# A change to a kernel

A Trainium2 kernel in raw Bass. Each change is traced through the code before it is run; then its result is given, and at the end why.

## The inputs

From the reference program:

~~~python
D_MODEL = 1024
BATCH = 1
SEQ = 256
DEPTH = 2
GRID_W = 64
CTX_LEN = 256
NORM_EPS = 1e-6
ROPE_BASE = 10000.0
DEEPNORM_ALPHA = (2.0 * DEPTH) ** 0.25
DEEPNORM_BETA = (8.0 * DEPTH) ** -0.25
MLA_HEADS = 8
MLA_Q_LORA = 256
MLA_KV_LORA = 128
MLA_NOPE = 64
MLA_ROPE = 32
MLA_V = 64
MLA_SCALE = (MLA_NOPE + MLA_ROPE) ** -0.5
DN_HEADS = 8
DN_HEAD_DIM = 64
DN_WIDTH = DN_HEADS * DN_HEAD_DIM
DN_CONV = 5
DN_CHUNK = 64
GQA_HEADS = 8
GQA_KV_HEADS = 2
GQA_GROUP = GQA_HEADS // GQA_KV_HEADS
GQA_HEAD_DIM = 64
GQA_SCALE = GQA_HEAD_DIM ** -0.5
WINDOW = 128
Q_BLOCK = 128
N_EXPERTS = 64
TOP_K = 8
N_GROUPS = 8
TOPK_GROUPS = 4
EXPERT_DIM = 256
SHARED_DIM = 256
ROUTED_SCALE = 2.5
EXPERT_BLOCK = 128
IN_SIZES = (MLA_Q_LORA, MLA_KV_LORA, MLA_ROPE,
            3 * DN_WIDTH, 2 * DN_HEADS, 2 * DN_HEADS, DN_WIDTH,
            GQA_HEADS * GQA_HEAD_DIM, GQA_KV_HEADS * GQA_HEAD_DIM, GQA_KV_HEADS * GQA_HEAD_DIM,
            3 * D_MODEL)
D_IN = sum(IN_SIZES)
~~~

The reference program's inputs, by name, type and shape:

~~~text
x: float32 [1, 256, 1024]
c: float32 [1, 1024]
ctx: float32 [1, 256, 1024]
c_ctx: float32 [1024]
w_ada: float32 [2, 1024, 6144]
b_ada: float32 [2, 6144]
w_in: float32 [2, 1024, 6336]
mla_q_norm: float32 [2, 256]
mla_kv_norm: float32 [2, 128]
w_uq: float32 [2, 256, 768]
w_ukv: float32 [2, 128, 1024]
dn_conv: float32 [2, 5, 1536]
dn_a_log: float32 [2, 2, 8]
dn_dt_bias: float32 [2, 2, 8]
dn_norm: float32 [2, 64]
gqa_sink: float32 [2, 8]
w_o_mla: float32 [2, 512, 1024]
w_o_dn: float32 [2, 512, 1024]
w_o_gqa: float32 [2, 512, 1024]
w_out: float32 [2, 1024, 1024]
ln1_g: float32 [2, 1024]
ln1_b: float32 [2, 1024]
w_router: float32 [2, 1024, 64]
router_bias: float32 [2, 64]
w_exp_gate: float32 [2, 64, 1024, 256]
w_exp_up: float32 [2, 64, 1024, 256]
w_exp_down: float32 [2, 64, 256, 1024]
w_sh_gate: float32 [2, 1024, 256]
w_sh_up: float32 [2, 1024, 256]
w_sh_down: float32 [2, 256, 1024]
ln2_g: float32 [2, 1024]
ln2_b: float32 [2, 1024]
~~~

## The kernel

This version passes the check below. Parts that the changes do not touch are left out, as marked.

~~~python
from contextlib import ExitStack
import numpy as np
import concourse.bass as bass
from concourse import mybir
F32 = mybir.dt.float32
I32 = mybir.dt.int32
ALU = mybir.AluOpType
ACT = mybir.ActivationFunctionType
AX = mybir.AxisListType
P = 128
D = 1024
KT = D // P
DEPTH = 2
SEG = 256
T = 2 * SEG
NT = T // P
# ... lines 17 to 30 left out
NE, TOPK, NG, TOPG = 64, 8, 8, 4
FE = 256
# ... lines 33 to 38 left out
FAR = 1 << 14
# ... lines 40 to 73 left out
        for f, nm in ((np.cos, "cos"), (np.sin, "sin")):
# ... lines 75 to 96 left out
        self.eng, self.sem, self.n = eng, sem, 0
    def add(self, ins):
        ins.then_inc(self.sem, 1)
        self.n += 1
    def sync(self):
        self.eng.wait_ge(self.sem, self.n)
    def run(self, ins):
        self.add(ins)
        self.sync()
def trunk(nc, a, out, depth=DEPTH):
    with ExitStack() as ctx:
# ... lines 108 to 111 left out
        def sem(name):
            if name not in taken:
                taken[name] = shared[len(taken)]
            return taken[name]
        def own_sem(name):
            return ctx.enter_context(nc.semaphore(name))
        X = sb("X", [P, NT, D])
        UT = sb("UT", [P, KT, T])
        CB = sb("CB", [P, NCONST])
        BIG = sb("BIG", [P, 27904 + 3 * 4096])
# ... lines 122 to 130 left out
        PS = ctx.enter_context(nc.psum_tensor("PS", [P, 8, 512], F32))
# ... lines 132 to 135 left out
        def cst(name):
            o, n = CAT[name]
            return CB[:, o:o + n]
        ident = cst("ident")
        def ar(off, *dims):
            n = int(np.prod(dims))
            v = AR[:, off:off + n]
            if len(dims) == 1:
                return v
            names = "abcde"[:len(dims)]
            return v.rearrange(f"p ({' '.join(names)}) -> p {' '.join(names)}", **{c: k for c, k in zip(names[1:], dims[1:])})
# ... lines 147 to 155 left out
        s_dve = own_sem("s_dve_chain")
# ... lines 157 to 227 left out
        def stage_mod():
            s_c, s_cs, s_ps, s_ev, s_st = (sem(f"s_mod_{x}") for x in ("c", "cs", "ps", "ev", "st"))
# ... lines 230 to 261 left out
        def stage_u(l, t0):
            nm = "s_u0_"
            s_m, s_u, s_tp, s_te, s_t1 = (sem(nm + x) for x in ("m", "u", "tp", "te", "t1"))
            mb, u, tmp = ar(B0 + 10240, 2, 2, D), ar(B0, 2, D), ar(B0 + 2048, 2, D)
            tiles = list(range(t0, NT))
# ... lines 267 to 338 left out
        O_MLA, O_GQA, _ = OT
# ... lines 340 to 344 left out
        def stage_mla(l, t0):
            s_g, s_ms, s_rt, s_cn, s_tp, s_te, s_pj, s_pe_, s_rq, s_kk, s_hp, s_he = (
# ... lines 347 to 491 left out
        def stage_attend(l, gqa, t0):
            nm = f"s_at{int(gqa)}_"
            s_sc, s_mx, s_ex, s_es, s_p, s_t, s_pt, s_pv, s_o = (sem(nm + x) for x in ("sc", "mx", "ex", "es", "p", "t", "pt", "pv", "o"))
# ... lines 495 to 513 left out
            def pe(e):
                def scores(s):
                    t, hp = steps[s]
# ... lines 517 to 544 left out
                def values(s):
                    t, hp = steps[s]
# ... lines 547 to 573 left out
            def act(e, ch):
                for s in range(n + late + 1):
# ... lines 576 to 596 left out
                    if p >= 0:
                        t, hp = steps[p]
                        e.wait_ge(s_pv, 2 * p + 2)
                        e.activation(dst[:, hp, t * P:(t + 1) * P], PS[:, 6, 0:P], ACT.Copy).then_inc(s_o, 1)
# ... lines 601 to 604 left out
            def sp_after(e):
                if l == 0 and gqa:
                    e.wait_ge(s_ae, len(ADA_LATER))
                    for part in parts:
                        ada_store(e, *part, s_ab)
                    e.wait_ge(s_ab, 96 * len(parts))
            def dve(e, ch):
                if gqa:
                    ch.run(e.tensor_scalar(nsink, sink, -1.0, None, ALU.mult))
                for s in range(n + 1):
                    if s < n:
                        t, hp = steps[s]
                        nk = keys(s)
                        for j in range(2):
                            i = 2 * s + j
                            e.wait_ge(s_sc, i + 1)
# ... lines 621 to 625 left out
                        if gqa:
                            ch.sync()
                            ch.run(e.tensor_tensor(pair(nmx, s), pair(nmx, s), nsink[:, 2 * hp:2 * hp + 2], ALU.min))
                            e.tensor_tensor(pair(ds, s), pair(nmx, s), sink[:, 2 * hp:2 * hp + 2], ALU.add).then_inc(s_mx, 1)
# ... lines 630 to 669 left out
        def stage_dn_prep(l, t0):
            nm = f"s_dp_"
            s_w, s_zp, s_xc, s_cv, s_sl, s_tp, s_te, s_cw, s_ab, s_sq, s_ss, s_rt, s_sc, s_nrm, s_nrp, s_qp, s_qe, s_g, s_gp, s_ga, s_gb, s_gz, s_rv, s_bg, s_dz, s_m, s_cd, s_df, s_e = (
                sem(nm + x) for x in ("w", "zp", "xc", "cv", "sl", "tp", "te", "cw", "ab", "sq", "ss", "rt", "sc", "nrm", "nrp", "qp", "qe", "g", "gp", "ga", "gb", "gz", "rv", "bg", "dz", "m", "cd", "df", "e"))
# ... lines 674 to 685 left out
            def act(e, ch):
# ... lines 687 to 699 left out
                def scalars():
                    e.wait_ge(s_gp, 1)
# ... lines 702 to 725 left out
                for m in range(12 + 2):
                    if m >= 2:
                        i = m - 2
                        e.wait_ge(s_tp, i + 1)
                        e.activation(DT[:, :, i * P:(i + 1) * P], PS[:, 2 + i % 2, :].rearrange("p (t c) -> p t c", t=NT), ACT.Copy).then_inc(s_te, 1)
# ... lines 731 to 744 left out
                    if m == 12:
                        for i in range(2 * NT):
# ... lines 747 to 749 left out
                            e.activation(dst[:, :, t * P:(t + 1) * P], PS[:, 4 + i % 2, :].rearrange("p (j q) -> p j q", j=4), ACT.Copy).then_inc(s_qe, 1)
                    if 1 <= m <= 12:
                        i = m - 1
                        e.wait_ge(s_cv, i + 1)
                        e.activation(YC[:, i % 2], YC[:, i % 2], ACT.Silu).then_inc(s_sl, 1)
                    if m < 12:
# ... lines 756 to 760 left out
                        e.activation(XC[:, m % 2, :, 2:2 + SEG], PS[:, m % 2, :].rearrange("p (s n) -> p s n", s=2), ACT.Copy).then_inc(s_xc, 1)
            def dve(e, ch):
# ... lines 763 to 792 left out
                def sums(t):
                    e.wait_ge(s_sq, t + 1)
                    e.tensor_reduce(ss[:, t, :], sq[:, t % 2, :].rearrange("p (h n) -> p h n", n=HD), AX.X, ALU.add).then_inc(s_ss, 1)
                def norms():
# ... lines 797 to 799 left out
                    e.sem_inc(s_sc, 1)
# ... lines 801 to 833 left out
            def pe(e):
# ... lines 835 to 840 left out
                def scalars():
# ... lines 842 to 848 left out
                    x.then_inc(s_gp, 1)
                def decays():
                    e.wait_ge(s_m, 1)
# ... lines 852 to 894 left out
            def pool(e, ch):
                e.wait_ge(s_zp, 4)
                e.wait_ge(s_g, 2)
                tri = cst("tri").rearrange("p (a b n) -> p a b n", a=1, b=1).broadcast_to([P, 2, 4, CH])
                for u in range(2):
                    m = e.tensor_tensor(DD[:, :, u], per_parity(g2[:, u, 0]), tri, ALU.mult)
                m.then_inc(s_m, 1)
                eye = cst("eye").rearrange("p (o a w) -> p o a w", o=1, w=2)
                ch.run(e.tensor_copy(odd(W0), eye[:, :, :, 1].broadcast_to([P, 2 * H, CH // 2])))
                e.wait_ge(s_bg, 1)
                for to, of in ((begs, beg), (egcs, egc)):
                    for d in range(2):
                        ch.run(e.tensor_copy(to[half(0), :, d], of[half(0), d]))
                        ch.run(e.tensor_copy(to[half(1), :, d], of[half(1), 1 - d]))
                e.wait_ge(s_dz, 1)
                for u in range(2):
                    e.wait_ge(s_e, u + 1)
                    ch.add(e.tensor_tensor(A0[:, :, u], DD[:, :, u], per_parity(beta[:, u, 0]), ALU.mult))
                ch.sync()
                first = cst("nlvl0").rearrange("p (o n) -> p o n", o=1).broadcast_to([P, 2 * H, CH // 2])
                e.tensor_tensor(even(W0), even(A0), first, ALU.mult)
                e.wait_ge(s_sc, 1)
                for t in range(2, NT):
                    qk = DT[:, t, 0:D].rearrange("p (h n) -> p h n", n=HD)
                    e.tensor_tensor(qk, qk, ss[:, t, :].rearrange("p (h o) -> p h o", o=1).broadcast_to([P, 16, HD]), ALU.mult).then_inc(s_nrp, 1)
# ... lines 920 to 924 left out
        def stage_dn_scan(l, t0):
            nm = f"s_ds_"
            (s_m, s_gc, s_df, s_e, s_fa, s_fm, s_dt, s_kk, s_kq, s_qk, s_a, s_n, s_n0, s_jm, s_vk, s_vb, s_kg, s_tk, s_tq,
             s_ws, s_t, s_wt, s_vn, s_kv, s_o1, s_o2, s_S, s_od, s_S2) = (sem(nm + x) for x in (
                 "m", "gc", "df", "e", "fa", "fm", "dt", "kk", "kq", "qk", "a", "n", "n0", "jm", "vk", "vb", "kg", "tk", "tq",
                 "ws", "t", "wt", "vn", "kv", "o1", "o2", "S", "od", "S2"))
            s_r, s_tr, s_tc, s_x, s_xm, s_y = ([sem(f"{nm}{x}{g}") for g in range(2)] for x in ("r", "tr", "tc", "x", "xm", "y"))
# ... lines 932 to 949 left out
            TT = spare(1024, 2, 2, 4, CH)
# ... lines 951 to 993 left out
            def pe(e):
                rev, blk = cst("rev"), cst("blk")
                quads = [(u, c, c if u == 0 else 1 - c) for u in range(2) for c in range(2)]
                def decays(s):
                    e.wait_ge(s_m, s + 1)
# ... lines 999 to 1043 left out
                def level_y(s, v, g):
                    e.wait_ge(s_xm[g], 5 * s + v)
                    e.wait_ge(s_tc[g], 5 * s + v)
                    W = W0 if v == 1 else TT
# ... lines 1048 to 1139 left out
            def act(e, ch):
# ... lines 1141 to 1157 left out
                def other_half(s, v):
                    for g in range(2):
# ... lines 1160 to 1165 left out
                        W = W0 if v == 1 else TT
# ... lines 1167 to 1169 left out
                def v_new(s, k):
                    e.wait_ge(s_wt, 2 * s + k + 1)
                    e.activation(VN, steps(0), ACT.Copy).then_inc(s_vn, 1)
                e.sem_inc(s_e, 2)
                turned_keys(0)
                for s in range(n):
# ... lines 1176 to 1187 left out
                    e.activation(VK.rearrange("p t h n -> p t (h n)"), PS[:, RT:RT + 2, :], ACT.Copy).then_inc(s_vk, 1)
# ... lines 1189 to 1197 left out
            def dve(e, ch):
# ... lines 1199 to 1202 left out
                def gram_tiles(s):
# ... lines 1204 to 1213 left out
                    e.tensor_tensor(w, w, over_heads(first(cst("eye"), 0).rearrange("p a b -> p (a b)"), 2 * H), ALU.add).then_inc(s_n0, 1)
# ... lines 1215 to 1220 left out
                def level_xm(s, v, g):
                    e.wait_ge(s_x[g], 5 * s + v)
                    e.tensor_tensor(flat(XM[:, g]), of_set(XY[g], 0), over_heads(cst(f"lvl{v}")), ALU.mult).then_inc(s_xm[g], 1)
# ... lines 1224 to 1299 left out
            def pool(e, ch):
                def decay_columns(s):
                    for u in range(2):
                        m = e.tensor_tensor(DD[:, :, u], per_parity(g2[:, u, s]), cst("tri").rearrange("p (a b n) -> p a b n", a=1, b=1).broadcast_to([P, 2, 4, CH]), ALU.mult)
                    m.then_inc(s_m, 1)
# ... lines 1305 to 1307 left out
                def first_factors(s):
# ... lines 1309 to 1312 left out
                    e.tensor_tensor(firsts(every(W0), 0), firsts(every(A[s % 2]), 0), over_heads(cst("nlvl0"), 2 * H), ALU.mult).then_inc(s_fm, 1)
                def query_factors(s):
                    if s in outs:
                        if s - 2 in outs:
                            e.wait_ge(s_o2, 4 * (s - 1 - outs[0]))
                        e.tensor_tensor(every(QKD[s % 2]), every(DD), over_heads(cst("tri"), 2 * H), ALU.mult).then_inc(s_dt, 1)
# ... lines 1319 to 1336 left out
                e.sem_inc(s_m, 1)
# ... lines 1338 to 1360 left out
        def stage_dn_out(l, t0):
            s_nw, s_sum, s_sq, s_ss, s_rt, s_z, s_o, s_tp, s_te = (sem(f"s_do_{x}") for x in ("nw", "sum", "sq", "ss", "rt", "z", "o", "tp", "te"))
# ... lines 1363 to 1367 left out
            tiles = range(t0, NT)
            nt = len(tiles)
            def act(e, ch):
                e.dma_start(nw, a["dn_norm"][l:l + 1, :].broadcast_to([P, HD])).then_inc(s_nw, 16)
                e.activation(zs[:, t0:NT], DZ[:, t0:NT], ACT.Silu).then_inc(s_z, 1)
# ... lines 1373 to 1378 left out
                for i, t in enumerate(tiles):
                    e.wait_ge(s_tp, i + 1)
                    e.activation(O_DN[:, :, t * P:(t + 1) * P], PS[:, 4 + i % 2, :].rearrange("p (j q) -> p j q", j=4), ACT.Copy).then_inc(s_te, 1)
# ... lines 1382 to 1430 left out
        def stage_merge(l, t0):
            nm = f"s_mg_"
            s_gp, s_sg, s_op, s_tm, s_mt, s_ld, s_yp, s_ye, s_var, s_std, s_nx, s_next, s_t1, s_u, s_tp, s_te = (
                sem(nm + x) for x in ("gp", "sg", "op", "tm", "mt", "ld", "yp", "ye", "var", "std", "nx", "next", "t1", "u", "tp", "te"))
            s_ud = [sem(f"{nm}ud{i}") for i in range(2)]
# ... lines 1436 to 1443 left out
            tiles = range(t0, NT)
            nt = len(tiles)
            src = (O_MLA, O_DN, O_GQA)
            def pe(e):
                for b in range(3):
                    for mt in range(KT):
# ... lines 1450 to 1453 left out
                        if i >= 2:
                            e.wait_ge(s_sg, i - 1)
                        for k in range(KT):
                            m = e.matmul(PS[:, i % 2, n0:T], w[:, k, (mt % 4) * P:(mt % 4 + 1) * P], UT[:, k, n0:T], start=k == 0, stop=k == KT - 1)
                        m.then_inc(s_gp, 1)
                        if mt % 4 == 3:
                            e.wait_ge(s_gp, i + 1)
# ... lines 1461 to 1476 left out
                for ti in range(nt + 1):
                    if ti < nt:
                        t = tiles[ti]
                        for c in range(2):
# ... lines 1481 to 1483 left out
                            if i >= 4:
                                e.wait_ge(s_ye, i - 3)
                            for k in range(KT):
                                m = e.matmul(PS[:, 4 + i % 4, :], MT[:, k, t * P:(t + 1) * P], w[c][:, k, :], start=k == 0, stop=k == KT - 1)
                            m.then_inc(s_yp, 1)
                    if ti == nt:
                        e.wait_ge(s_yp, 2 * nt)
# ... lines 1491 to 1502 left out
            def act(e, ch):
# ... lines 1504 to 1506 left out
                for i in range(3 * KT):
                    e.wait_ge(s_gp, i + 1)
                    if i >= KT:
                        e.wait_ge(s_tm, i - KT + 1)
                    e.activation(SGb[:, i % KT, n0:T], PS[:, i % 2, n0:T], ACT.Sigmoid).then_inc(s_sg, 1)
                e.wait_ge(s_op, 3 * KT)
                modulation(e, l, (3, 4), mb, s_next, range(t0 // 2, 2))
                for i, t in enumerate(tiles):
# ... lines 1515 to 1517 left out
                    for g in range(2):
                        e.wait_ge(s_tp, 2 * i + g + 1)
                        e.activation(UT[:, 4 * g:4 * g + 4, t * P:(t + 1) * P],
                                     PS[:, (2 * i + g) % 4, :].rearrange("p (k q) -> p k q", k=4), ACT.Copy).then_inc(s_te, 1)
                for q in range(2):
                    e.wait_ge(s_ud[q], 8 * nt)
            def dve(e, ch):
                for i in range(3 * KT):
                    mt = i % KT
                    e.wait_ge(s_op, i + 1)
                    e.wait_ge(s_sg, i + 1)
# ... lines 1529 to 1531 left out
                    e.tensor_tensor(o, SGb[:, mt, n0:T], PS[:, 2 + i % 2, n0:T], ALU.mult).then_inc(s_tm, 1)
                e.wait_ge(s_ld, 64 if t0 == 0 else 48)
                e.wait_ge(s_next, 64 if t0 == 0 else 32)
                for ti, t in enumerate(tiles):
                    for c in range(2):
                        i = 2 * ti + c
                        e.wait_ge(s_yp, i + 1)
                        o = slice(c * 512, (c + 1) * 512)
                        e.tensor_tensor(ty[:, i % 2, :], PS[:, 4 + i % 4, :], GM[:, t // 2, 0, o], ALU.mult).then_inc(s_ye, 1)
                        e.wait_ge(s_ye, i + 1)
# ... lines 1542 to 1546 left out
                    e.wait_ge(s_t1, ti + 1)
                    if ti >= 2:
                        e.wait_ge(s_tp, 2 * (ti - 1))
                        e.wait_ge(s_ud[ti % 2], 16 * (ti // 2))
                    e.tensor_tensor(u[:, ti % 2, :], tmp[:, ti % 2, :], mb[:, t // 2, 0, :], ALU.add).then_inc(s_u, 1)
            def pool(e, ch):
                for i in range(KT, 3 * KT):
                    e.wait_ge(s_tm, i + 1)
                    if i >= 2 * KT:
                        e.wait_ge(s_mt, i - 2 * KT + 1)
                    mt = i % KT
                    e.tensor_tensor(MT[:, mt, n0:T], MT[:, mt, n0:T], TM[:, i % 2, n0:T], ALU.add).then_inc(s_mt, 1)
            return dict(act=act, pe=pe, dve=dve, pool=pool)
        FS = ar(0, NT, D)
        R0 = 4096
        DEST = ar(R0, NT, NE)
        RV = ar(R0 + 256, NT, NE)
        WK = sm(1000, TOPK, NT)
        M0 = R0 + 512
        XG = ar(M0, 2, 512)
# ... lines 1567 to 1574 stand in the diff
            SC, SEL, MK, W, EQ, CUM, RM, TMP = (ar(Q0 + 256 * i, NT, NE) for i in range(8))
            PR = ar(Q0 + 2048, NT, NG, NG)
            PE_ = ar(Q0 + 2304, NT, NG, NG)
            M8 = ar(Q0 + 2560, NT, NG, 8)
            BIAS = ar(Q0 + 2816, NE)
            CNT, NBK, CB_, T64 = (ar(Q0 + 2880 + 64 * i, NE) for i in range(4))
# ... lines 1581 to 1586 stand in the diff
            be, over, v1, v2, CATOT = (sm(268 + i, 1) for i in range(5))
            NA, CA = (ar(Q0 + 4736 + 64 * i, NE) for i in range(2))
            PLA, PLB = (ar(Q0 + 4864 + 80 * i, NBASE) for i in range(2))
            def tb(v, n):
                return v.rearrange("p (o n) -> p o n", o=1).broadcast_to([P, nt, n])
            def act(e, ch):
                e.dma_start(BIAS, a["router_bias"][l:l + 1, :].broadcast_to([P, NE])).then_inc(s_b, 16)
                e.wait_ge(s_lg, 1)
# ... lines 1595 to 1613 stand in the diff
                    for k in range(KT):
                        m = e.matmul(PS[:, 0, t * NE:(t + 1) * NE], UT[:, k, t * P:(t + 1) * P], w[:, k, :], start=k == 0, stop=k == KT - 1)
                m.then_inc(s_lg, 1)
                e.wait_ge(s_lg, 1)
                e.sem_inc(s_wfree, 1)
                landed(e, ("shgu", l))
                landed(e, ("shd", l))
                wg, wu = slot(("shgu", l), 0, KT, FE), slot(("shgu", l), KT * FE, KT, FE)
                wd = slot(("shd", l), 0, 2, D)
                for i in range(nt + 1):
# ... lines 1624 to 1634 stand in the diff
                        if j >= 1:
                            e.wait_ge(s_he, j)
# ... lines 1637 to 1650 stand in the diff
                                e.wait_ge(s_ye, 2 * j + c - 1)
                            for k in range(2):
                                m = e.matmul(PS[:, 6 + c, :], HTs[:, j % 2, k, :], wd[:, k, c * 512:(c + 1) * 512], start=k == 0, stop=k == 1)
# ... lines 1654 to 1666 stand in the diff
                for t in tiles:
                    for g in range(NG):
# ... lines 1669 to 1676 stand in the diff
                ch.add(e.tensor_tensor(PR[:, R], gj, gi, ALU.is_gt))
                ch.run(e.tensor_tensor(PE_[:, R], gj, gi, ALU.is_equal))
                ch.run(e.tensor_tensor(PE_[:, R], PE_[:, R], low, ALU.mult))
                ch.run(e.tensor_tensor(PR[:, R], PR[:, R], PE_[:, R], ALU.add))
                ch.run(e.tensor_reduce(RK[:, R], PR[:, R], AX.X, ALU.add))
                ch.run(e.tensor_scalar(GMK[:, R], RK[:, R], float(TOPG), None, ALU.is_lt))
                ch.run(e.tensor_scalar(RK[:, R], GMK[:, R], 1.0, -MASKED, ALU.subtract, ALU.mult))
                def grp(v):
                    return v.rearrange("p t (g o) -> p t g o", o=1).broadcast_to([P, nt, NG, 8])
# ... lines 1686 to 1692 left out
                ch.add(e.tensor_tensor(MK[:, R], SEL[:, R], thr, ALU.is_gt))
                ch.run(e.tensor_tensor(EQ[:, R], SEL[:, R], thr, ALU.is_equal))
                ch.run(e.tensor_reduce(NGT[:, R], MK[:, R], AX.X, ALU.add))
                ch.run(e.tensor_scalar(NGT[:, R], NGT[:, R], -1.0, float(TOPK), ALU.mult, ALU.add))
                ones = cst("ones")[:, 0:NE]
                for t in tiles:
                    ch.add(e.tensor_tensor_scan(CUM[:, t, :], ones, EQ[:, t, :], 0.0, ALU.mult, ALU.add))
                ch.sync()
                ch.run(e.tensor_tensor(CUM[:, R], CUM[:, R], NGT[:, R].rearrange("p (t o) -> p t o", o=1).broadcast_to([P, nt, NE]), ALU.is_le))
# ... lines 1702 to 1727 stand in the diff
                for b in range(1, nt * P // CAP):
                    ch.run(e.scalar_tensor_tensor(out=NBK, in0=CNT, scalar=float(b * CAP), in1=NBK, op0=ALU.is_gt, op1=ALU.add))
                pos = PS[:, 1, t0 * NE:NT * NE].rearrange("p (t n) -> p t n", t=nt)
                if t0:
                    ch.run(e.tensor_tensor_scan(CB_, ones, NBK, 0.0, ALU.mult, ALU.add))
                    ch.run(e.tensor_tensor(T64, CB_, NBK, ALU.subtract))
                    ch.run(e.tensor_scalar(T64, T64, float(CAP), 1.0, ALU.mult, ALU.add))
                    ch.run(e.tensor_tensor(DEST[:, R], pos, tb(T64, NE), ALU.add))
# ... lines 1736 to 1741 stand in the diff
                else:
                    ch.run(e.tensor_scalar(NA, CNT, float(CAP), None, ALU.is_gt))
                    for m in range(2, T // (2 * CAP) + 1):
                        ch.run(e.scalar_tensor_tensor(out=NA, in0=CNT, scalar=float((2 * m - 1) * CAP), in1=NA, op0=ALU.is_gt, op1=ALU.add))
                    ch.run(e.scalar_tensor_tensor(out=NBK, in0=NA, scalar=-2.0, in1=NBK, op0=ALU.mult, op1=ALU.add))
                    ch.add(e.tensor_tensor_scan(CA, ones, NA, 0.0, ALU.mult, ALU.add))
                    ch.run(e.tensor_tensor_scan(CB_, ones, NBK, 0.0, ALU.mult, ALU.add))
                    ch.run(e.tensor_copy(CATOT, CA[:, NE - 1:NE]))
                    ch.run(e.tensor_tensor(be, CA[:, NE - 1:NE], CB_[:, NE - 1:NE], ALU.add))
# ... lines 1751 to 1755 left out
                    ch.run(e.tensor_scalar(T64, CB_, cst("rowid"), None, ALU.is_le))
                    ch.run(e.tensor_reduce(be, T64, AX.X, ALU.add))
                    ch.add(e.tensor_scalar(BEI[:, 1:2], be, float(NE - 1), None, ALU.min))
                    ch.run(e.tensor_tensor(v1, cst("rowid"), over, ALU.add))
                    ch.run(e.tensor_scalar(T64, CB_, v1, None, ALU.is_le))
                    ch.run(e.tensor_reduce(v2, T64, AX.X, ALU.add))
                    ch.run(e.tensor_scalar(T64, CA, cst("rowid"), None, ALU.is_le))
                    ch.run(e.tensor_reduce(v1, T64, AX.X, ALU.add))
                    ch.run(e.tensor_tensor(v2, v2, v1, ALU.subtract))
# ... lines 1765 to 1770 stand in the diff
                    ch.add(e.tensor_tensor(CA, CA, NA, ALU.subtract))
                    ch.run(e.tensor_scalar(NA, NA, 2.0 * CAP, None, ALU.mult))
                    ch.run(e.tensor_scalar(CA, CA, 2.0 * CAP, 1.0, ALU.mult, ALU.add))
                    ch.add(e.tensor_tensor(DEST[:, R], pos, tb(CA, NE), ALU.add))
                    ch.run(e.tensor_tensor(TMP[:, R], pos, tb(NA, NE), ALU.is_ge))
                    ch.run(e.tensor_tensor(TMP[:, R], TMP[:, R], tb(T64, NE), ALU.mult))
                    ch.run(e.tensor_tensor(DEST[:, R], DEST[:, R], TMP[:, R], ALU.add))
                    places = BASE.rearrange("p (n b) -> p n b", b=3)
                    tb_ = cst("iota")[:, 0:NBASE]
                    ch.run(e.tensor_scalar(be, over, float(CAP), float(AFTER_A), ALU.mult, ALU.add))
                    ch.add(e.tensor_scalar(places[:, :, 2], tb_, float(CAP), float(AFTER_A), ALU.mult, ALU.add))
                    ch.add(e.tensor_scalar(places[:, :, 0], tb_, 2.0 * CAP, None, ALU.mult))
                    ch.add(e.tensor_scalar(places[:, :, 1], tb_, 2.0 * CAP, float(CAP), ALU.mult, ALU.add))
                    ch.add(e.tensor_scalar(PLB, tb_, -float(CAP), be, ALU.mult, ALU.add))
                    ch.run(e.tensor_scalar(PLA, tb_, CATOT, None, ALU.is_ge))
                    ch.run(e.tensor_tensor(PLB, PLB, PLA, ALU.mult))
                    ch.run(e.tensor_tensor(places[:, :, 0], places[:, :, 0], PLB, ALU.add))
                    ch.run(e.scalar_tensor_tensor(out=places[:, :, 1], in0=PLA, scalar=-float(8 * AFTER_A), in1=places[:, :, 1], op0=ALU.mult, op1=ALU.add))
# ... lines 1789 to 1797 stand in the diff
            return (2, 1, 2, 1) if t0 == 0 else (1, 1, 1, 1)
        def stage_experts(l, t0):
            m_ = moe[l] = {k: [sem(f"s_moe_{k}{q}") for q in range(2)] for k in MOE} | moe_dma[l]
            s_own = sem("s_moe_own")
            s_tick = sem("s_moe_tick")
            m_["wl"] = [sem(f"s_moe_wl{i}") for i in range(SLOTS)]
            tiles = range(t0, NT)
            XT = ar(M0 + 1024, 2, 4, P)
            HB = ar(M0 + 2048, 2, FE)[half(1)]
            SGL = ar(M0 + 2560, 2, FE)[half(1)]
# ... lines 1808 to 1814 left out
            W = expert_slots()
# ... lines 1816 to 1825 left out
            def gather(e, b):
                q, col = b % 2, b % nb
                e.indirect_dma_start(out=XG[:, q, :], out_offset=None, in_=u_d.rearrange("t (h n) -> (t h) n", h=2),
                                     in_offset=bass.IndirectOffsetOnAxis(ap=IXG[:, col:col + 1], axis=0),
                                     bounds_check=2 * T - 1, oob_is_err=False).then_inc(s("xg", q), 16)
            def scatter(e, q):
                e.indirect_dma_start(out=y_d.rearrange("t (h n) -> (t h) n", h=2), out_offset=bass.IndirectOffsetOnAxis(ap=IXS[:, q:q + 1], axis=0),
                                     in_=YB[:, q, :], in_offset=None,
                                     bounds_check=2 * TOPK * T - 1, oob_is_err=False).then_inc(s("sc", q), 16)
            def pool(e, ch):
                e.wait_ge(s_own, 4)
                for q in range(2):
                    scatter(e, q)
                for b in range(3):
                    e.wait_ge(s("ixd", b % 2), upto(0, b))
                    if b == 2:
                        e.wait_ge(s("tr", 0), 1)
                    gather(e, b)
                with e.Fori(0, pairs(e)) as i:
                    for b in range(nb + 1):
                        if b < nb:
                            e.wait_ge(s("ixd", 1 - b % 2), upto(i, b + 3))
                            e.sem_inc(s_tick, 1)
                            gather(e, b + 3)
                        if b:
                            e.wait_ge(s("ye", 1 - b % 2), upto(i, b - 1, 2))
                            e.sem_inc(s_tick, 1)
                            scatter(e, 1 - b % 2)
# ... lines 1854 to 1862 left out
            def rows_of_slots(e, q):
                e.matmul(PS[:, 7, CAP:CAP + 1], ROWS[used, q], cst("first32")[used], start=True, stop=True).then_inc(s("ixp", q), 1)
            def down(e, i, b):
                q, sl = b % 2, slot_of[b]
                e.wait_ge(s("hte", q), upto(i, b))
                e.wait_ge(s("ye", q), upto(i, b))
# ... lines 1869 to 1917 left out
            def act(e, ch):
                def turned_rows(q):
                    e.activation(XT[:, q], PS[:, q, :].rearrange("p (k n) -> p k n", k=4), ACT.Copy).then_inc(s("xt", q), 1)
                def both_halves(q):
                    e.activation(ROWS[used, q], PS[used, 7, 0:CAP].rearrange("p (o n) -> p o n", o=1).broadcast_to([32 * len(tiles), 2, CAP]), ACT.Copy).then_inc(s("re", q), 1)
# ... lines 1923 to 1929 left out
                with e.Fori(0, pairs(e)) as i:
                    for b in range(nb):
# ... lines 1932 to 1934 left out
                        e.activation(SGL[:, q, :], PS[half(0), 2 + q, 0:FE], ACT.Silu).then_inc(s("sg", q), 1)
# ... lines 1936 to 1943 left out
                        e.activation(HT[:, q], PS[:, 4, 0:P].rearrange("p (k n) -> p k n", k=2), ACT.Copy).then_inc(s("hte", q), 1)
                n = pairs(e)
                for q in range(2):
                    e.wait_ge(s("xg", q), upto(n, 2 - q) * 16)
                    ch.run(e.activation(LAST, ident[:, 0:1], ACT.Copy))
                    e.wait_ge(s("sc", q), upto(n, 0) * 16)
                    ch.run(e.activation(LAST, ident[:, 0:1], ACT.Copy))
            def dve(e, ch):
                def one_hot(q, blk, sl, turn, own, used=None):
# ... lines 1953 to 1955 left out
                    e.tensor_tensor(DC[:, t0:NT].rearrange("p (t o) -> p t o", o=1), DEST[:, t0:NT, bass.ds(x, 1)],
                                    base[:, bass.ds(blk, 1)].rearrange("p (t o) -> p t o", o=1).broadcast_to([P, len(tiles), 1]), ALU.subtract).then_inc(s_own, 1)
                    e.tensor_copy(RC[:, t0:NT].rearrange("p (t o) -> p t o", o=1), RV[:, t0:NT, bass.ds(x, 1)]).then_inc(s_own, 1)
# ... lines 1959 to 1962 left out
                def indices(b, own):
                    q, col = b % 2, b % nb
                    e.tensor_scalar(IXV[:, col:col + 1], PS[:, 7, CAP:CAP + 1], cst("halfid"), None, ALU.add).then_inc(s_own, 1)
                    e.wait_ge(s_own, own + 1)
                    e.tensor_scalar(IXG[:, col:col + 1], IXV[:, col:col + 1], 2 * FAR | (2 * T - 1), None, ALU.bitwise_and).then_inc(s("ixd", q), 1)
                def results(i, b, own):
                    q = b % 2
                    e.wait_ge(s("y", q), upto(i, b, nb // 2 + 1))
                    e.wait_ge(s("sc", q), upto(i, b) * 16)
                    e.tensor_copy(IXS[:, q:q + 1], IXV[:, b:b + 1]).then_inc(s_own, 1)
                    e.wait_ge(s_own, own + 1)
                    e.tensor_copy(YB[:, q, :], PS[:, 5 + q, :]).then_inc(s("ye", q), 1)
                for q in range(2):
                    for x in ("h", "ye"):
                        e.sem_inc(s(x, q), 1)
                    e.memset(IXS[:, q:q + 1], 2 * FAR).then_inc(s_own, 1)
# ... lines 1979 to 1983 left out
                with e.Fori(0, pairs(e)) as i:
                    for b in range(nb):
# ... lines 1986 to 1988 left out
                        e.wait_ge(s("sg", q), upto(i, b))
                        e.wait_ge(s("ht", q), upto(i, b))
                        e.tensor_tensor(HB[:, q, :], SGL[:, q, :], PS[half(1), 2 + q, 0:FE], ALU.mult).then_inc(s("h", q), 1)
# ... lines 1992 to 1999 left out
        def load_experts(sp, l, done):
            m_ = moe[l]
            W = expert_slots()
# ... lines 2003 to 2006 left out
            with sp.Fori(0, n) as i:
                for sl in range(SLOTS):
# ... lines 2009 to 2014 left out
                    sp.dma_start(W[:, sl, 4096:6144], a["w_exp_down"][l, bass.ds(x, 1)].rearrange("o (p k) n -> p (o k n)", k=2)).then_inc(m_["wl"][sl], 16)
        def stage_combine(l, t0):
            more = l < depth - 1
            nm = f"s_cb_"
            s_ld, s_dg, s_sm, s_dn, s_ad, s_var, s_std, s_x, s_t1, s_u, s_tp, s_te, s_out = (
                sem(nm + x) for x in ("ld", "dg", "sm", "dn", "ad", "var", "std", "x", "t1", "u", "tp", "te", "out"))
            NB, KB = 4, 2
            s_yr = [sem(f"{nm}yr{i}") for i in range(NB)]
# ... lines 2023 to 2029 left out
            tiles = range(t0, NT)
            nt = len(tiles)
# ... lines 2032 to 2035 left out
            def act(e, ch):
                def load(i):
# ... lines 2038 to 2042 left out
                    e.dma_start(YR[:, i % NB], y_d.rearrange("(k t) d -> t k d", k=TOPK)[t * P:(t + 1) * P, k:k + KB, :]).then_inc(s_yr[i % NB], 16)
# ... lines 2044 to 2057 left out
                for i, t in enumerate(tiles):
# ... lines 2059 to 2063 left out
                    if more:
                        for g in range(2):
                            e.wait_ge(s_tp, 2 * i + g + 1)
                            e.activation(UT[:, 4 * g:4 * g + 4, t * P:(t + 1) * P],
                                         PS[:, (2 * i + g) % 4, :].rearrange("p (k q) -> p k q", k=4), ACT.Copy).then_inc(s_te, 1)
                    else:
                        e.wait_ge(s_x, i + 1)
                        e.dma_start(out[0, (t - 2) * P:(t - 1) * P, :], X[:, t, :]).then_inc(s_out, 16)
                if not more:
                    e.wait_ge(s_out, 16 * nt)
# ... lines 2074 to 2099 left out
            def dve(e, ch):
                def first(i):
                    t = tiles[i]
                    loaded(e, i * per)
                    e.scalar_tensor_tensor(out=FS[:, t, :], in0=YR[:, i * per % NB, 0, :], scalar=WK[:, 0, t:t + 1], in1=FS[:, t, :], op0=ALU.mult, op1=ALU.add).then_inc(s_dn, 1)
# ... lines 2105 to 2174 left out
        def run_sync(sp, n):
            nonlocal ended
            if n == 0:
                send(sp, 3)
                for i in range(4):
                    sp.dma_start(X[:, i, :], (a["ctx"][0], a["x"][0])[i // 2][(i % 2) * P:(i % 2 + 1) * P, :]).then_inc(s_const, 16)
# ... lines 2181 to 2237 left out
~~~

## The check

Each version is built for the chip and then run in the instruction-level simulator with its race detector on. The run must end, and the outputs must be finite and agree with the reference within bounds. A version can fail by a data race, a semaphore race, a deadlock, NaN or inf, wrong values, a read of memory that it has not written, or a refusal by the build. The simulator fills memory that was never written with NaN and refuses most reads of bytes that still belong to an earlier tile. The race detector takes semaphore waits and drains, with what follows from them, as order. Queue order serves between TensorE's matmuls and transposes, except in the row-tile case below; on another engine it does not order a compute instruction's write after an earlier compute instruction's read, whatever the distance. It also counts as data races, when nothing orders them, two engines on one PSUM bank and 32-partition quadrant, reads included; two matmuls from different row tiles of one tiling mode into one bank and quadrant; and two Pool instructions in which different Q7 cores both read or both write the same 16 partitions, the cores being counted from each operand's start partition. A wait on an engine's compute instruction covers its earlier compute instructions. Most reads of SBUF or PSUM bytes last written under another tensor's name are refused, padding included.

## Change 1, to the kernel above

~~~diff
--- before.py
+++ after.py
@@ -1567,8 +1567,8 @@
         BASE = ar(M0 + 7300, NBASE * 3)
         def stage_route(l, t0):
             nm = f"s_ro_"
-            s_b, s_lg, s_sc, s_m, s_ct, s_ti, s_be, s_gp, s_sg, s_h, s_hp, s_he, s_yp, s_ye, s_cs = (
-                sem(nm + x) for x in ("b", "lg", "sc", "m", "ct", "ti", "be", "gp", "sg", "h", "hp", "he", "yp", "ye", "cs"))
+            s_b, s_lg, s_sc, s_m, s_ct, s_bi, s_be, s_gp, s_sg, s_h, s_hp, s_he, s_yp, s_ye = (
+                sem(nm + x) for x in ("b", "lg", "sc", "m", "ct", "bi", "be", "gp", "sg", "h", "hp", "he", "yp", "ye"))
             tiles = range(t0, NT)
             nt = len(tiles)
             Q0 = M0 + 2048
@@ -1581,6 +1581,7 @@
             HS = ar(Q0 + 3200, 2, FE)
             SGs = ar(Q0 + 3712, 2, FE)
             HTs = ar(Q0 + 4224, 2, 2, P)
+            UPs = ar(Q0 + 5056, 2, FE)
             GS, RK, GMK = (sm(128 + 32 * i, NT, NG) for i in range(3))
             V8, NGT, SUM = sm(224, NT, 8), sm(256, NT), sm(260, NT)
             n64 = sm(264, 1)
@@ -1595,19 +1596,37 @@
                 e.activation(SC[:, t0:NT], PS[:, 0, t0 * NE:NT * NE].rearrange("p (t n) -> p t n", t=nt), ACT.Sigmoid).then_inc(s_sc, 1)
                 for i in range(nt):
                     e.wait_ge(s_gp, i + 1)
-                    e.activation(SGs[:, i % 2], PS[:, 2 + i % 2, 0:FE], ACT.Silu).then_inc(s_sg, 1)
+                    if i >= 2:
+                        e.wait_ge(s_h, i - 1)
+                    e.activation(SGs[:, i % 2], PS[:, 2 + i % 2, 0:FE], ACT.Silu)
+                    e.activation(UPs[:, i % 2], PS[:, 2 + i % 2, FE:2 * FE], ACT.Copy).then_inc(s_sg, 1)
                     e.wait_ge(s_hp, i + 1)
                     e.activation(HTs[:, i % 2], PS[:, 4, 0:256].rearrange("p (k q) -> p k q", k=2), ACT.Copy).then_inc(s_he, 1)
                     for c in range(2):
                         e.wait_ge(s_yp, 2 * i + c + 1)
                         e.activation(FS[:, t0 + i, c * 512:(c + 1) * 512], PS[:, 6 + c, :], ACT.Copy).then_inc(s_ye, 1)
-                e.wait_ge(s_ti, 1)
+            def sp_after(e):
+                e.wait_ge(s_bi, 1)
                 nl = 2 if t0 == 0 else 1
                 e.dma_start(blk_d[0:nl * P].rearrange("(p c) o -> p (c o)", c=nl), BEI[:, 0:nl]).then_inc(s_be, 16)
                 e.wait_ge(s_be, 16)
                 e.dma_start(EXPERT[:, 0:nl * P], blk_d[0:nl * P].rearrange("p o -> o p")).then_inc(s_be, 16)
                 e.wait_ge(s_be, 32)
+            def pool(e, ch):
+                for i in range(nt):
+                    e.wait_ge(s_sg, i + 1)
+                    if i >= 2:
+                        e.wait_ge(s_hp, i - 1)
+                    e.tensor_tensor(HS[:, i % 2], SGs[:, i % 2], UPs[:, i % 2], ALU.mult).then_inc(s_h, 1)
             def pe(e):
+                def counts():
+                    e.wait_ge(s_m, 1)
+                    for t in tiles:
+                        for t2 in range(t0, t + 1):
+                            m = e.matmul(PS[:, 1, t * NE:(t + 1) * NE], cst("ones" if t2 < t else "before"), MK[:, t2, :], start=t2 == t0, stop=t2 == t)
+                    for t in tiles:
+                        m = e.matmul(PS[:, 1, 256:256 + NE], cst("ones"), MK[:, t, :], start=t == t0, stop=t == NT - 1)
+                    m.then_inc(s_ct, 1)
                 landed(e, ("router", l))
                 w = slot(("router", l), 0, KT, NE)
                 for t in tiles:
@@ -1624,11 +1643,13 @@
                     if i < nt:
                         t = t0 + i
                         if i >= 2:
-                            e.wait_ge(s_h, i - 1)
+                            e.wait_ge(s_sg, i - 1)
                         for half, ww in ((0, wg), (1, wu)):
                             for k in range(KT):
                                 m = e.matmul(PS[:, 2 + i % 2, half * FE:(half + 1) * FE], UT[:, k, t * P:(t + 1) * P], ww[:, k, :], start=k == 0, stop=k == KT - 1)
                         m.then_inc(s_gp, 1)
+                    if i == 1:
+                        counts()
                     if i >= 1:
                         j = i - 1
                         e.wait_ge(s_h, j + 1)
@@ -1637,14 +1658,6 @@
                         for k in range(2):
                             m = e.transpose(PS[:, 4, k * P:(k + 1) * P], HS[:, j % 2, k * P:(k + 1) * P], ident)
                         m.then_inc(s_hp, 1)
-                        if j == nt - 1:
-                            e.wait_ge(s_m, 1)
-                            for t in tiles:
-                                for t2 in range(t0, t + 1):
-                                    m = e.matmul(PS[:, 1, t * NE:(t + 1) * NE], cst("ones" if t2 < t else "before"), MK[:, t2, :], start=t2 == t0, stop=t2 == t)
-                            for t in tiles:
-                                m = e.matmul(PS[:, 1, 256:256 + NE], cst("ones"), MK[:, t, :], start=t == t0, stop=t == NT - 1)
-                            m.then_inc(s_ct, 1)
                         e.wait_ge(s_he, j + 1)
                         for c in range(2):
                             if j >= 1:
@@ -1654,13 +1667,9 @@
                             m.then_inc(s_yp, 1)
                 e.wait_ge(s_yp, 2 * nt)
                 e.sem_inc(s_wfree, 2)
-            def shared_hidden(e, i):
-                e.wait_ge(s_sg, i + 1)
-                if i >= 2:
-                    e.wait_ge(s_hp, i - 1)
-                e.tensor_tensor(HS[:, i % 2], SGs[:, i % 2], PS[:, 2 + i % 2, FE:2 * FE], ALU.mult).then_inc(s_h, 1)
             def dve(e, ch):
                 R = slice(t0, NT)
+                ch.run(e.memset(XG, 0.0))
                 e.wait_ge(s_b, 16)
                 e.wait_ge(s_sc, 1)
                 ch.run(e.tensor_tensor(SEL[:, R], SC[:, R], tb(BIAS, NE), ALU.add))
@@ -1669,8 +1678,6 @@
                         ch.add(e.max(M8[:, t, g, :], SEL[:, t, g * 8:(g + 1) * 8]))
                 ch.sync()
                 ch.run(e.tensor_tensor(GS[:, R], M8[:, R, :, 0], M8[:, R, :, 1], ALU.add))
-                if 0 < nt:
-                    shared_hidden(e, 0)
                 gj = GS[:, R].rearrange("p t (o j) -> p t o j", o=1).broadcast_to([P, nt, NG, NG])
                 gi = GS[:, R].rearrange("p t (i o) -> p t i o", o=1).broadcast_to([P, nt, NG, NG])
                 low = cst("glow").rearrange("p (o i j) -> p o i j", o=1, i=NG).broadcast_to([P, nt, NG, NG])
@@ -1702,26 +1709,11 @@
                 ch.run(e.tensor_tensor(EQ[:, R], EQ[:, R], CUM[:, R], ALU.mult))
                 ch.run(e.tensor_tensor(MK[:, R], MK[:, R], EQ[:, R], ALU.add))
                 e.sem_inc(s_m, 1)
-                if 1 < nt:
-                    shared_hidden(e, 1)
                 ch.run(e.tensor_tensor(W[:, R], SC[:, R], MK[:, R], ALU.mult))
                 ch.run(e.tensor_reduce(SUM[:, R], W[:, R], AX.X, ALU.add))
                 ch.run(e.reciprocal(NGT[:, R], SUM[:, R]))
                 ch.run(e.tensor_tensor(W[:, R], W[:, R], NGT[:, R].rearrange("p (t o) -> p t o", o=1).broadcast_to([P, nt, NE]), ALU.mult))
                 ch.run(e.tensor_scalar(W[:, R], W[:, R], ROUTED_SCALE, None, ALU.mult))
-                for t in tiles:
-                    ch.add(e.tensor_tensor_scan(RM[:, t, :], ones, MK[:, t, :], 0.0, ALU.mult, ALU.add))
-                ch.sync()
-                ch.run(e.tensor_tensor(RM[:, R], RM[:, R], MK[:, R], ALU.mult))
-                if 2 < nt:
-                    shared_hidden(e, 2)
-                for k in range(TOPK):
-                    ch.run(e.scalar_tensor_tensor(out=TMP[:, R], in0=RM[:, R], scalar=float(k + 1), in1=W[:, R], op0=ALU.is_equal, op1=ALU.mult))
-                    ch.run(e.tensor_reduce(WK[:, k, R], TMP[:, R], AX.X, ALU.add))
-                if 3 < nt:
-                    shared_hidden(e, 3)
-                ch.run(e.tensor_scalar(RV[:, R], RM[:, R], 2.0 * T, -2.0 * (T + FAR), ALU.mult, ALU.add))
-                ch.run(e.tensor_tensor(RV[:, R], RV[:, R], cst("tokid")[:, R].rearrange("p (t o) -> p t o", o=1).broadcast_to([P, nt, NE]), ALU.add))
                 e.wait_ge(s_ct, 1)
                 ch.run(e.tensor_copy(CNT, PS[:, 1, 256:256 + NE]))
                 ch.run(e.tensor_scalar(NBK, CNT, 0.0, None, ALU.is_gt))
@@ -1736,6 +1728,7 @@
                     ch.run(e.tensor_scalar(T64, CB_, cst("rowid"), None, ALU.is_le))
                     ch.run(e.tensor_reduce(be, T64, AX.X, ALU.add))
                     ch.run(e.tensor_scalar(BEI[:, 0:1], be, float(NE - 1), None, ALU.min))
+                    e.sem_inc(s_bi, 1)
                     ch.run(e.tensor_scalar(be, CB_[:, NE - 1:NE], 1.0 / SLOTS, None, ALU.mult))
                     ch.run(e.tensor_scalar(CNT[:, 0:TURNS[t0 > 0]], cst("iota")[:, 0:TURNS[t0 > 0]], be, None, ALU.is_lt))
                     ch.run(e.tensor_reduce(n64, CNT[:, 0:TURNS[t0 > 0]], AX.X, ALU.add))
@@ -1765,6 +1758,7 @@
                     ch.run(e.tensor_scalar(be, CA[:, NE - 1:NE], cst("rowid"), None, ALU.is_le))
                     ch.run(e.scalar_tensor_tensor(out=v1, in0=v2, scalar=be, in1=v1, op0=ALU.mult, op1=ALU.add))
                     ch.run(e.tensor_scalar(BEI[:, 0:1], v1, float(NE - 1), None, ALU.min))
+                    e.sem_inc(s_bi, 1)
                     ch.run(e.tensor_tensor(T64, CB_, NBK, ALU.subtract))
                     ch.run(e.tensor_scalar(T64, T64, float(CAP), float(AFTER_A), ALU.mult, ALU.add))
                     ch.run(e.scalar_tensor_tensor(out=T64, in0=CA, scalar=-2.0 * CAP, in1=T64, op0=ALU.mult, op1=ALU.add))
@@ -1789,9 +1783,16 @@
                 ch.run(e.tensor_tensor(DEST[:, R], DEST[:, R], MK[:, R], ALU.mult))
                 ch.run(e.tensor_scalar(DEST[:, R], DEST[:, R], 1.0, None, ALU.subtract))
                 ch.run(e.tensor_copy(NPAIR[:, :], n64[0:1]))
-                ch.run(e.memset(XG, 0.0))
-                e.sem_inc(s_ti, 1)
-            return dict(act=act, pe=pe, dve=dve)
+                for t in tiles:
+                    ch.add(e.tensor_tensor_scan(RM[:, t, :], ones, MK[:, t, :], 0.0, ALU.mult, ALU.add))
+                ch.sync()
+                ch.run(e.tensor_tensor(RM[:, R], RM[:, R], MK[:, R], ALU.mult))
+                for k in range(TOPK):
+                    ch.run(e.scalar_tensor_tensor(out=TMP[:, R], in0=RM[:, R], scalar=float(k + 1), in1=W[:, R], op0=ALU.is_equal, op1=ALU.mult))
+                    ch.run(e.tensor_reduce(WK[:, k, R], TMP[:, R], AX.X, ALU.add))
+                ch.run(e.tensor_scalar(RV[:, R], RM[:, R], 2.0 * T, -2.0 * (T + FAR), ALU.mult, ALU.add))
+                ch.run(e.tensor_tensor(RV[:, R], RV[:, R], cst("tokid")[:, R].rearrange("p (t o) -> p t o", o=1).broadcast_to([P, nt, NE]), ALU.add))
+            return dict(act=act, pe=pe, dve=dve, pool=pool, sp_after=sp_after)
         def expert_slots():
             return BIG[:, 27904 - 2 * 6144:27904 + 2 * 6144].rearrange("p (s n) -> p s n", s=SLOTS)
         def blocks_of_slots(t0):
~~~

### Trace

1. The diff in order.
 - Semaphores: `s_ti` and `s_cs` go, `s_bi` comes.
 - New buffer `UPs = ar(Q0 + 5056, 2, FE)`.
 - ACT: `SGs` now waits on `s_h`. A second activation copies the up half of bank 2/3 to `UPs` and carries `s_sg`. The block-table DMAs leave ACT for `sp_after`, behind `s_bi`.
 - Pool: new body writing `HS` from `SGs` and `UPs`, incrementing `s_h`.
 - PE: `counts()` (bank 1, `s_ct`) moves from j == nt-1 to i == 1. The gate/up matmuls wait on `s_sg` instead of `s_h`.
 - DVE: `shared_hidden` goes, `memset(XG)` moves to the front, and the `RM`/`WK`/`RV` block moves to the end. `sem_inc(s_bi, 1)` follows the `BEI[:, 0:1]` write in both branches.
 - The return adds pool and sp_after.

2. Deadlock around `counts()`. At i = 0, PE writes bank 2 and `s_gp` becomes 1. At i = 1 it writes bank 3 (`s_gp` = 2), then waits `s_m` ≥ 1. DVE reaches `sem_inc(s_m, 1)` after `s_b` 16 and `s_sc` 1. `s_sc` comes from ACT after `s_lg`, which PE posted earlier. ACT meanwhile holds at `wait_ge(s_hp, 1)` for i = 0, which PE gives after counts. DVE before `s_m` no longer needs anything from ACT beyond `s_sc`. There is no cycle. With nt = 2, i == 1 is still reached. With nt = 4 it is reached once.

3. Middle trip, i = 2 (nt = 4). PE waits `s_sg` ≥ 1 before rewriting bank 2. `s_sg` sits on the `UPs` copy, and a wait on an engine's compute instruction covers its earlier compute instructions, so the Silu read of bank 2 is covered too. ACT at i = 2 waits `s_gp` 3 and `s_h` 1, so Pool's read of slot 0 of `SGs` and `UPs` is over. Pool at i = 2 waits `s_sg` 3 and `s_hp` 1, and `s_hp` 1 means the transposes of `HS[0]` are done. Last trip, i = 3: `s_h` 2, `s_hp` 2, the same reasoning on slot 1. The ring itself is sound.

4. Pool legality. The operands `HS`, `SGs` and `UPs` are all in SBUF. The Trainium skill (PSUM page) forbids GpSimd any PSUM operand, and the copy to `UPs` is what avoids one. Both inputs and the output start at partition 0, so the cores stay on their own partitions.

5. Bank use. Counts go to bank 1, gate/up to banks 2 and 3, transposes to bank 4, down to banks 6 and 7. DVE reads bank 1 only after `s_ct`, and PE does not return to bank 1. DVE no longer reads banks 2 and 3. No conflict shows.

6. Does `UPs` have its bytes to itself? `FE` = 256, so `UPs` spans Q0 + 5056 to Q0 + 5568. `HTs` is Q0 + 4224 to 4736, `NA`/`CA` 4736 to 4864, `PLA` from 4864 and `PLB` from 4944, ending by about 5024 if NBASE ≤ 80, as the step of 80 implies. Those are clear. But `Q0 = M0 + 2048`, so `UPs` spans M0 + 7104 to M0 + 7616, with slot 0 up to M0 + 7360. The first context line of the diff reads `BASE = ar(M0 + 7300, NBASE * 3)`. `BASE` therefore begins inside `UPs[:, 0]`, 60 columns before its end, whatever NBASE is. If NBASE exceeds 20 it reaches into slot 1 as well. In absolute columns: M0 = 4608, Q0 = 6656, `UPs` 11712 to 12224, `BASE` from 11908.

7. Is `BASE` live in this stage? In the `t0 == 0` branch DVE runs `places = BASE.rearrange("p (n b) -> p n b", b=3)` and writes `places[:, :, 2]`, `places[:, :, 0]` and `places[:, :, 1]` on all partitions, then rereads 0 and 1 in the following operations. The experts' `one_hot` later takes a `base`. So these are live writes over columns that ACT writes and Pool reads.

8. Does something order them? What DVE waits for in this stage: `s_b`, `s_sc`, its own chain, `s_ct`. `s_ct` comes from PE at i = 1, which had waited for `s_m` and earlier events only. It does not wait for `s_sg`, so even ACT's i = 0 copy into `UPs[:, 0]` is not covered by it. ACT's i = 2 copy waits `s_gp` 3 and `s_h` 1. `s_gp` 3 comes after counts in PE order but says nothing about DVE's `places` writes. Pool waits only on `s_sg` and `s_hp`. Thus ACT write of `UPs[:, 0]` at i = 2 and DVE write of `places` have no path in either direction, and Pool's read at i = 2 has none either. Lines 1751 to 1755 are left out, but they sit in DVE's computation of block numbers; no removed or printed line hints at a wait on `s_h` or `s_sg` there.

9. Did the old code give such an order? Formerly `UPs` did not exist, so `BASE` had no neighbour in use. Nothing needed one.

10. Remaining moves, briefly. `XG` is M0 to M0 + 1024, below Q0, so the early memset touches nothing of this stage. The late `RM` block reads `MK` and `W`, which no printed line overwrites. `TMP` is used by the `t0 == 0` branch and then reused, with `ch.run` between. The early `s_m` still follows the final `MK` write. `sp_after` waits `s_bi`, which is given after a synced `BEI[:, 0:1]`; `BEI[:, 1:2]` was added earlier to the same chain and covered by the later `run`. The first DMA completes at 16 before the second reads `blk_d`. `s_be` has one producer at a time. Where `sp_after` is called is left out.

11. Weighing. Waits, banks and the moved blocks hold on the printed lines. The overlap of `UPs` with `BASE` is fixed by arithmetic, and the t0 = 0 form of the stage runs ACT, Pool and DVE on it without order on every schedule. Values might also be damaged if a `UPs` copy lands after `places`, but the race detector should object first. Forecast: a data race in SBUF between ACT's or Pool's use of `UPs` and DVE's writes of `BASE`.

Verdict before the run: it fails with a data race (chance of passing: 4 in 100).

### Result

The version failed with a data race.

~~~text
RaceCondition: Single-core race (core 0)
WRITE(BIG) without proper synchronization with prior op READ(BIG) which is Pool instruction #89, but this WRITE is only synchronized with Pool instructions through #88.
Prior Instruction I-7427 :  PL TensorTensor wait:S[s_stage26]>=1 out=[dt.float32@BIG_set+9856:[[40192, 128], [1, 256]]] in=[dt.float32@BIG_set+10368:[[40192, 128], [1, 256]], dt.float32@BIG_set+11712:[[40192, 128], [1, 256]]] op=AluOpType.mult  update:S[s_stage27]++1
Current Instruction I-8629 : DVE TensorScalarPtr wait:S[s_dve_chain]>=371 out=[dt.float32@BIG_set+11910:[[40192, 128], [3, 66]]] in=[dt.float32@CB_set+2625:[[2951, 128], [1, 66]], 64, 131072] op0=AluOpType.mult reverse0=False op1=AluOpType.add reverse1=False apply_transpose=False is_tensor_scalar_addr=False is_scalar_tensor_tensor=False is_tensor_tensor_scan=False negate_second_output=False  update:S[s_dve_chain]++1
~~~

## Trying a fix

Step 6 found it, with steps 7 and 8. The Pool operand at `BIG_set+11712`, 256 columns, is `UPs[:, 0]`; the DVE output at 11910, step 3, count 66, is `places[:, :, 2]` in `BASE`. `UPs` needs columns unused by this stage: M0+1024 to M0+1536.

~~~diff
--- before.py
+++ after.py
@@ -1582,5 +1582,5 @@
             SGs = ar(Q0 + 3712, 2, FE)
             HTs = ar(Q0 + 4224, 2, 2, P)
-            UPs = ar(Q0 + 5056, 2, FE)
+            UPs = ar(M0 + 1024, 2, FE)
             GS, RK, GMK = (sm(128 + 32 * i, NT, NG) for i in range(3))
             V8, NGT, SUM = sm(224, NT, 8), sm(256, NT), sm(260, NT)
~~~

`UPs` becomes 5632 to 6144: `XG` ends at 5632 and `Q0` starts at 6656, so no printed routing buffer shares it, and no extra space is needed. `XT` takes these columns only in the experts' stage, which already reuses routing columns such as Q0. The remaining risk is a hidden user there, or a second fault in the left-out call of `sp_after`. The ring's waits hold on the printed lines, so passing is likely. Chance of passing: 88 in 100.

The patched version passed the check.

The pass confirms that the overlap of `UPs` with `BASE` was the fault and that nothing else in the change trips the check; the patched version was not run on a chip. The patch cures the fault: the shared bytes are gone, no wait was added and every other line of the change stands. The printed lines show no other place with the same slip.

## Why change 1 failed

The rule that decides the case is the check's own, repeated in its message: a write needs a wait or a drain, or what follows from one, to order it after another engine's earlier read of the same bytes. PE gives `s_ct` inside `counts()` before its first wait on `s_h`, so nothing carries Pool's read to DVE.

The `BASE` writes stand in the passing kernel too. There `UPs` did not exist, and the product read the up half from PSUM.

A chip is exposed too, since the overview page of the Trainium skill calls unsynced access to the same memory a real hazard. Pool could read block bases as up-half values, or a later ACT copy could destroy `BASE` (not run).

The trace in hindsight. Step 6 decided it, by reducing `UPs` and `BASE` to one origin. Steps 7 and 8 supplied the live writes and the missing wait, and they hold.

Step 8 worked its pairs at i = 2, while the message names Pool's i = 0 read; its remark that `s_ct` does not wait for `s_sg` covers that trip as well.

NBASE was left open and is 66, so `BASE` reaches slot 1 and `PLB` ends at Q0 + 5010, inside step 6's bound. Step 8 had to pass over lines 1751 to 1755, and the result shows no saving wait there. The patched version's pass bears out, for the simulator, what steps 2, 3 and 10 found of `counts()`, the ring and the late `RM` block, and it settles the call of `sp_after` that step 10 could not see.

To carry over. When a change adds a scratch buffer at a hand-written offset, reduce its range and every neighbour's, including views defined outside the stage from another base, to the same origin. For any overlap, check whether a wait or a drain, or what follows from one, orders the engines that use each side.
